# A change to a kernel

A Trainium2 kernel in raw Bass. Each change is traced through the code before it is run; then its result is given, and at the end why.

## The inputs

From the reference program:

~~~python
D_MODEL = 2048
BATCH = 1
SEQ = 256
DEPTH = 2
DEC_BATCH = 1
DEC_SEQ = 32
PAST_LEN = 512
CHUNK = 64
N_META = 16
N_A = DEPTH // 2
N_B = DEPTH - N_A
A_INNER = 2 * D_MODEL
A_HEADS = 8
A_HEAD_DIM = A_INNER // A_HEADS
CONV_W = 4
B_HEADS = 16
B_HEAD_DIM = D_MODEL // B_HEADS
B_WIDTH = B_HEADS * B_HEAD_DIM
Q_BLOCK = 128
EPS = 1e-6
kernel_name = "yoco_mlstm_fox_streaming_step"
~~~

The reference program's inputs, by name, type and shape:

~~~text
x_prompt: float32 [1, 256, 2048]
x_sample: float32 [1, 32, 2048]
cache_k: float32 [1, 512, 16, 128]
cache_v: float32 [1, 512, 16, 128]
cache_logf: float32 [1, 512, 16]
state_C: float32 [1, 1, 8, 512, 512]
state_n: float32 [1, 1, 8, 512]
state_m: float32 [1, 1, 8]
state_conv: float32 [1, 1, 3, 4096]
meta_tokens: float32 [16, 2048]
a_norm_g: float32 [1, 2048]
a_w_in: float32 [1, 2048, 8192]
a_conv_w: float32 [1, 4, 4096]
a_conv_b: float32 [1, 4096]
a_wq: float32 [1, 8, 512, 512]
a_wk: float32 [1, 8, 512, 512]
a_wv: float32 [1, 8, 512, 512]
a_w_gate: float32 [1, 12288, 16]
a_b_gate: float32 [1, 16]
a_out_g: float32 [1, 8, 512]
a_skip: float32 [1, 4096]
a_w_out: float32 [1, 4096, 2048]
kv_norm_g: float32 [2048]
w_kvf: float32 [2048, 4112]
b_f: float32 [16]
k_norm_g: float32 [16, 128]
b_norm_g: float32 [1, 2048]
b_w_in: float32 [1, 2048, 4096]
q_norm_g: float32 [1, 16, 128]
b_w_out: float32 [1, 2048, 2048]
~~~

## The kernel

This version passes the check below. Parts that the changes do not touch are left out, as marked.

~~~python
from contextlib import ExitStack
import concourse.bass as bass
from concourse import mybir
F32 = mybir.dt.float32
F32R = mybir.dt.float32r
ALU = mybir.AluOpType
ACT = mybir.ActivationFunctionType
AX = mybir.AxisListType
P = 128
D = 2048
KD = D // P
HEADS = 8
HD = 512
HT = HD // P
INNER = HEADS * HD
META, SEQ, DEC, PAST = 16, 256, 32, 512
TP = META + SEQ
T = TP + DEC
TILES = [(0, 128), (128, 128), (256, T - 256)]
TAIL = T - 256
# ... lines 21 to 23 left out
EPS = 1e-6
NEG = -1e30
SLOTS = 4
CW = 256
GRP = 4
# ... lines 29 to 32 left out
CONV_N = XW - PAD
class Count:
    def __init__(self, a, b=0, loop=0):
        self.a, self.b, self.loop = a, b, loop
    def __add__(self, k):
        return Count(self.a + k, self.b, self.loop)
    def times(self, k):
        return Count(self.a * k, self.b * k, self.loop)
    def turn(self, n):
        assert self.b % n == 0
        return self.a % n
    def rounds(self, n):
        assert self.b % n == 0
        return Count(self.a // n, self.b // n, self.loop)
    @property
    def value(self):
        return self.loop * self.b + self.a if self.b else self.a
def wait(eng, sem, count):
    if isinstance(count, Count):
        if count.b or count.a > 0:
            eng.wait_ge(sem, count.value)
    elif count > 0:
        eng.wait_ge(sem, count)
class Own:
    def __init__(self, eng, sem, start=0):
        self.eng, self.sem, self.n = eng, sem, start
    def done(self, instruction):
        instruction.then_inc(self.sem, 1)
        self.n += 1
    def wait(self, back=0):
        self.eng.wait_ge(self.sem, self.n - back)
# ... lines 64 to 66 left out
def trunk(nc, i, o):
    whole = ExitStack()
    with whole:
        def sem(name):
            return whole.enter_context(nc.semaphore(name))
        def sb(name, shape, dt=F32, stack=whole):
            return stack.enter_context(nc.sbuf_tensor(name, shape, dt))
        acc = [whole.enter_context(nc.psum_tensor(f"acc{b}", [P, 512], F32)) for b in range(4)]
        aux = [whole.enter_context(nc.psum_tensor(f"aux{b}", [P, 512], F32)) for b in range(4)]
        ident = sb("ident", [P, P])
        ones = sb("ones", [P, P])
        xT = sb("xT", [P, KD, T])
        par = sb("par", [P, 400])
        cell = sb("cell", [1, 1])
        rstd_row = sb("rstd_row", [P, T])
# ... lines 82 to 85 left out
        SC0, GA0, GKV0, GB0, N00 = 224, 320, 336, 352, 368
        landed = [sem(f"landed{s}") for s in range(SLOTS)]
# ... lines 88 to 91 left out
        dve_own = sem("dve_own")
        act_own = sem("act_own")
        pool_own = sem("pool_own")
        def load_chunk(sp, n, src):
            s = n.turn(SLOTS)
            wait(sp, lo_made, n + (1 - SLOTS))
            sp.dma_start(raw[:, s, :, :], src.rearrange("(k p) c -> p k c", p=P)).then_inc(landed[s], 16)
        def high_part(act, n):
            s = n.turn(SLOTS)
            wait(act, landed[s], (n.rounds(SLOTS) + 1).times(16))
            wait(act, used, n + (1 - SLOTS))
            act.activation(w_hi[:, s, :, :], raw[:, s, :, :], ACT.Copy).then_inc(hi_made, 1)
        def low_part(dve, n):
            s = n.turn(SLOTS)
            wait(dve, hi_made, n + 1)
            dve.tensor_tensor(w_lo[:, s, :, :], raw[:, s, :, :], w_hi[:, s, :, :].bitcast(F32),
                              ALU.subtract).then_inc(lo_made, 1)
        def products(pe, n, tile, x_hi, x_lo, k0, first, last):
            s = n.turn(SLOTS)
            wait(pe, lo_made, n + 1)
            for m in range(2):
# ... lines 113 to 117 left out
                for k in range(4):
# ... lines 119 to 123 left out
                    mm = pe.matmul(acc[b][:, 0:width], wl, x_hi[:, k0 + k, :], start=False,
# ... lines 125 to 128 left out
        ph = whole.enter_context(ExitStack())
        xg_hi = sb("xg_hi", [P, KD, T], F32R, ph)
        xg_lo = sb("xg_lo", [P, KD, T], F32R, ph)
        q_new = sb("q_new", [P, HEADS, HT, DEC], F32, ph)
        conv_end = sb("conv_end", [P, 2, PAD, 32], F32, ph)
        gate_sum = aux[3]
# ... lines 135 to 155 stand in the diff
            own.done(dve.tensor_tensor(t, t, v, ALU.mult))
            own.wait()
            own.done(dve.tensor_scalar(t, t, -0.5, 1.5, ALU.mult, ALU.add))
# ... lines 159 to 267 stand in the diff
        kt_in = sb("kt_in", [STRIP, 2, HD], F32, ph)
        S_in = sb("S_in", [P, 576], F32, ph)
        n_in = sb("n_in", [P, HD], F32, ph)
        both = sb("both", [P, 3, P], F32R, ph)
# ... lines 272 to 276 left out
        n0 = sb("n0", [P, HT], F32, ph)
# ... lines 278 to 290 left out
        wg = sb("wg", [P, 12, 40], F32, p1)
# ... lines 292 to 316 left out
        row = {name: sb(f"row_{name}", [HEADS, T], F32, pg) for name in
# ... lines 318 to 387 left out
        def state_turns(ahead, chunk, event, head0):
# ... lines 389 to 419 left out
                chunk("o", Count(LAST - 1), n, j, tile)
                side(END_OUT, j, Count(LAST))
            for n, j, tile in last_out_steps:
# ... lines 423 to 428 stand in the diff
                    col = h.times(HD) + CW * (j // 4)
                    src = i["a_w_in"][0, 512 * (j % 4):512 * (j % 4 + 1), bass.ds(col.value, CW)]
                    load_chunk(sp, n, src)
                def qkv_load(n, h, j):
                    w = (i["a_wq"], i["a_wk"], i["a_wv"])[j // 2]
                    src = w[0].rearrange("h r c -> (h r) c")[bass.ds(h.times(HD).value, HD),
                                                             CW * (j % 2):CW * (j % 2 + 1)]
                    load_chunk(sp, n, src)
                def z_load(n, h, j):
                    col = h.times(HD) + (INNER + CW * (j // 4))
# ... lines 439 to 446 stand in the diff
                            xm_load(n, h + 1, j)
                        else:
                            qkv_load(n, h, j - 8)
# ... lines 450 to 467 left out
            def _(act):
                def convolved(h, m):
                    wait(act, conv_made, h.times(HT) + (m + 1))
# ... lines 471 to 475 left out
                    wait(act, silu_made, h.times(HT) + (m + 1))
                    act.activation(xc_hi[:, m, :], xc[:, m, :], ACT.Copy).then_inc(xc_made, 1)
                def by_token(h, pieces=range(2, 8)):
                    for k in pieces:
                        u = h.times(8) + k
                        wait(act, post_ready, u + 1)
                        dst, stored = ((k_tok, k_stored), (v_tok, v_stored))[(k - 2) // 3]
# ... lines 483 to 486 left out
                        act.activation(dst[0:n, t, :], aux[u.turn(2)][0:n, :],
                                       ACT.Copy).then_inc(post_free[u.turn(2)], 1)
                def take_qkv(h, n, j, tile):
                    for m in range(2):
                        u = tile + m
                        src = acc[u.turn(4)]
                        wait(act, used, n + 1)
                        d = 2 * (j % 2) + m
                        dst = (q_T, k_T, v_T)[(j - 8) // 2]
                        if dst is q_T:
                            act.activation(q_new[:, h.value, d, :], src[:, TP:T], ACT.Copy)
                        act.activation(dst[:, d, :], src[:, 0:T], ACT.Copy,
                                       scale=HD ** -0.5 if dst is k_T else 1.0).then_inc(acc_free[u.turn(4)], 1)
                def turn(h, first=False):
                    for n, j, tile in mix_steps(h):
                        high_part(act, n + 2)
                        if 1 <= j < 5:
                            convolved(h, j - 1)
                        if 4 <= j < 7 and not first:
# ... lines 506 to 515 stand in the diff
                h = Count(LAST)
                for n, j, tile in last_z[:4]:
                    high_part(act, n + 2)
# ... lines 519 to 521 left out
                for n, j, tile in last_qkv:
                    high_part(act, n + 2)
                    take_qkv(h, n, j, tile)
                def rows_1():
                    act.wait_ge(g_dve, 1)
                    act.activation(row["e"][:, :], row["abs"][:, :], ACT.Exp, scale=-1.0).then_inc(g_act, 1)
                    act.wait_ge(g_act, 1)
                    act.activation(row["l"][:, :], row["e"][:, :], ACT.Ln, bias=1.0).then_inc(g_act, 1)
                def rows_2():
                    act.wait_ge(g_dve, 2)
                    act.dma_start(m_dram, spread[0:8, :]).then_inc(g_neg, 16)
                    act.activation(turned_rows[32:40, :], row["m"][:, :], ACT.Exp, scale=-1.0).then_inc(g_act, 1)
# ... lines 534 to 537 left out
                    act.activation(spread[32:40, TP:T], spread[0:8, TP:T], ACT.Exp, bias=m0[:, 0:1]).then_inc(g_act, 1)
                    act.wait_ge(g_act, 6)
                    act.dma_start(a_dram, spread[32:40, TP:T]).then_inc(g_decay, 16)
                    for s, (t0, t1) in enumerate(TAILS):
                        act.activation(strip_rows[:, s, :].rearrange("p (r c) -> p r c", c=32),
                                       turned_rows[:, t0:t1].unsqueeze(1).to_broadcast([P, 3, 32]), ACT.Copy).then_inc(g_act, 1)
# ... lines 544 to 553 left out
                def exps(h):
                    wait(act, exp_in, h + 1)
                    for t, c0, c1, n in ((0, 0, T, P), (1, T, SP0, P), (3, SP0, SS0, STRIP), (4, SS0, SS0 + TAIL, STRIP)):
                        ins = act.activation(Dm[0:n, c0:c1], Dm[0:n, c0:c1], ACT.Exp,
                                             bias=cols[0:n, t, bass.ds((h + U_COL).value, 1)])
                    ins.then_inc(exp_made, 1)
                def high_values(h):
                    wait(act, kv_landed, (h + 1).times(KV_LOADS))
                    wait(act, b_ready, h.times(USES))
                    act.activation(v_hi[:, :, :], v_in[:, :, :].bitcast(F32), ACT.Copy).then_inc(v_hi_made, 1)
                def high_tails(h):
                    act.activation(vt[:, :, :], vt_in[:, :, :], ACT.Copy).then_inc(vt_hi_made, 1)
                def high_keys(h):
                    for t in range(2):
                        ins = act.activation(k_hi[:, t, :], k_in[:, t, :].bitcast(F32), ACT.Copy,
                                             scale=cols[:, t, bass.ds((h + WP_COL).value, 1)])
                    ins.then_inc(k_hi_made, 1)
                def high_key_tails(h):
                    for s, col in enumerate((WP_COL, WS_COL)):
                        ins = act.activation(kt[:, s, :], kt_in[:, s, :], ACT.Copy,
                                             scale=cols[0:STRIP, 3 + s, bass.ds((h + col).value, 1)])
                    ins.then_inc(kt_hi_made, 1)
                def high_pairs(h):
                    wait(act, p_made, h + 1)
                    act.activation(P_hi[:, 0:SP0], Dm[:, 0:SP0], ACT.Copy)
                    act.activation(P_hi[0:STRIP, SP0:SS0 + TAIL], Dm[0:STRIP, SP0:SS0 + TAIL],
                                   ACT.Copy).then_inc(p_hi_made, 1)
# ... lines 581 to 590 left out
                def inverse_norm(h):
                    wait(act, var_ready, h + 1)
                    act.activation(st[:, 5, :], st[:, 4, :], ACT.Ln).then_inc(ln_made, 1)
                    wait(act, ln_made, h + 1)
                    act.activation(st[:, 6, :], st[:, 5, :], ACT.Exp, scale=-0.5).then_inc(exp_y, 1)
                def take_state(h, d):
# ... lines 597 to 599 left out
                    act.activation(C_out[:, d % 2, :], aux[u.turn(3)][:, :], ACT.Copy).then_inc(b_free[u.turn(3)], 1)
                def high_hz(h, m):
                    wait(act, gated, h.times(HT) + (m + 1))
                    act.activation(hz_hi[:, m, :], zs[:, m, :], ACT.Copy).then_inc(hz_hi_made, 1)
# ... lines 604 to 626 left out
                def ahead(n):
                    high_part(act, n + 2)
# ... lines 629 to 633 left out
                        act.dma_start(a_row[:, :, :], a_dram.unsqueeze(0).to_broadcast([P, HEADS, DEC])).then_inc(g_decay, 16)
                        high_values(Count(0))
                        high_tails(Count(0))
# ... lines 637 to 650 stand in the diff
                        u = tile + (m - m0)
                        wait(dve, used, n + 1)
                        dve.tensor_tensor(xm[:, m, PAD:PAD + TP], acc[u.turn(4)][:, 0:TP], rstd_row[:, 0:TP], ALU.mult)
                        dve.tensor_tensor(xm[:, m, XW - DEC:XW], acc[u.turn(4)][:, TP:T], rstd_row[:, TP:T],
                                          ALU.mult).then_inc(acc_free[u.turn(4)], 1)
                    wait(dve, acc_free[u.turn(4)], u.rounds(4) + 1)
                    tiles = bass.ds((h.times(HT) + m0).value, 2)
                    state = par[:, SC0:SC0 + 96].rearrange("p (j m) -> p m j", m=32)
                    end = conv_end[:, :, :, :].rearrange("p s j m -> p s m j")
                    dve.tensor_copy(end[:, 0, tiles, :], xm[:, m0:m0 + 2, TP:TP + PAD])
                    dve.tensor_copy(end[:, 1, tiles, :], xm[:, m0:m0 + 2, XW - PAD:XW])
                    own.done(dve.tensor_copy(xm[:, m0:m0 + 2, PAD + TP:PAD + TP + PAD], state[:, tiles, :]))
                def convolve(h, m):
                    own.wait()
                    tile = h.times(HT) + m
                    for j in range(CONV):
                        w = par[:, bass.ds((tile + (CONV_W0 + 32 * j)).value, 1)]
                        if j == 0:
                            b = par[:, bass.ds((tile + CONV_B0).value, 1)]
                            ins = dve.tensor_scalar(cv[:, m, :], xm[:, m, 0:CONV_N], w, b, ALU.mult, ALU.add)
                        else:
                            ins = dve.scalar_tensor_tensor(cv[:, m, :], xm[:, m, j:j + CONV_N], w, cv[:, m, :],
                                                           ALU.mult, ALU.add)
                        if j < CONV - 1:
                            own.done(ins)
                            own.wait()
                    ins.then_inc(conv_made, 1)
                def finish(h, m):
                    wait(dve, xc_made, h.times(HT) + (m + 1))
# ... lines 680 to 687 left out
                    dve.tensor_tensor(xc_lo[:, m, :], xc[:, m, :], xc_hi[:, m, :].bitcast(F32),
                                      ALU.subtract).then_inc(qkv_ready, 1)
                def gate_weights(h):
                    wait(dve, wg_landed, (h + 1).times(48))
                    wait(dve, post_ready, h.times(8))
                    dve.tensor_copy(wg[:, :, 0:8], wg_in[:, :, 0:8])
                    dve.tensor_copy(wg[:, :, 32:40], wg_in[:, :, 8:16]).then_inc(wg_ready, 1)
                def take_pairs(h):
# ... lines 696 to 699 left out
                    dve.tensor_copy(S_st[:, T:480], aux[1][:, 0:T - P])
                    dve.tensor_copy(S_st[0:TAIL, 480:528], aux[1][0:TAIL, T - P:T - P + TAIL])\
                       .then_inc(post_free[1], 1)
# ... lines 703 to 708 stand in the diff
                            convolve(h + 1, j - 8)
                        if j == 2 and not first:
                            gate_weights(h + -1)
                        if j == 3:
                            take_xm(h + 1, 0, n, tile)
                        if j == 4 and not first:
# ... lines 715 to 728 stand in the diff
                def take_z(n, m0, tile):
                    for m in (m0, m0 + 1):
                        u = tile + (m - m0)
                        wait(dve, used, n + 1)
                        dve.tensor_tensor(zs[:, m, :], acc[u.turn(4)][:, 0:T], rstd_row[:, :],
# ... lines 734 to 746 left out
                def masks():
                    dve.wait_ge(g_mask, 10)
                    for r in (32, 64):
                        dve.tensor_copy(mask[r:r + 32, SP0:SS0 + TAIL], mask[0:32, SP0:SS0 + TAIL]).then_inc(g_mask, 1)
# ... lines 751 to 841 left out
                def low_pairs(h):
# ... lines 843 to 845 left out
                    low = P_hi[32:64, SP0:SS0 + TAIL]
                    dve.tensor_tensor(low, Dm[32:64, SP0:SS0 + TAIL], low.bitcast(F32),
                                      ALU.subtract).then_inc(p_lo_made, 1)
                def low_values(h):
# ... lines 850 to 852 left out
                    low = vt[64:96, :, :]
# ... lines 854 to 860 left out
                def low_key_tails(h):
                    wait(dve, kt_hi_made, h + 1)
                    for s, col in enumerate((WP_COL, WS_COL)):
                        low = kt[32:64, s, :]
                        ins = dve.scalar_tensor_tensor(low, kt_in[32:64, s, :],
# ... lines 866 to 868 left out
                def norm(h):
                    wait(dve, den_ready, h + 1)
                    for t, (_, n) in enumerate(TILES):
                        ins = dve.tensor_copy(st[0:n, 0, t:t + 1], aux[3][0:n, 2 * t:2 * t + 1])
# ... lines 873 to 930 left out
                def event(h, e):
# ... lines 932 to 952 left out
                    elif e[0] == "X":
# ... lines 954 to 958 left out
                        wait(dve, hz_ready, (h + 1).times(HT))
# ... lines 960 to 971 left out
            def _(pe):
# ... lines 973 to 1000 left out
                def x_products(n, j, tile):
                    products(pe, n, tile, xg_hi, xg_lo, 4 * (j % 4), j % 4 == 0, j % 4 == 3)
                def qkv_products(h, n, j, tile):
                    wait(pe, qkv_ready, (h + 1).times(HT))
                    x = (xc_hi, xc_lo) if j < 12 else (xm_hi, xm_lo)
                    products(pe, n, tile, *x, 0, True, True)
                def turn(h, first=False):
                    for n, j, tile in mix_steps(h):
                        if 4 <= j < 8 and not first:
                            post(h + -1, (2 * j - 8, 2 * j - 7))
                        if j < 8:
# ... lines 1012 to 1022 stand in the diff
                for n, j, tile in last_z[:4]:
                    post(Count(LAST - 1), (2 * j, 2 * j + 1))
                    x_products(n, j, tile)
                for n, j, tile in last_qkv:
                    qkv_products(Count(LAST), n, j, tile)
                for n, j, tile in last_z[4:]:
# ... lines 1029 to 1032 left out
                    x_products(n, j, tile)
# ... lines 1034 to 1119 left out
                def chunk(kind, h, n, j, tile):
                    if kind == "z":
                        x_products(n, j, tile)
                    else:
                        wait(pe, hz_ready, (h + 1).times(HT))
                        products(pe, n, tile, hz_hi, hz_lo, 0, True, True)
                def head0(j):
                    if j == 0:
                        turn_rows()
                state_turns(lambda n: None, chunk, event, head0)
# ... lines 1130 to 1136 stand in the diff
                        pool.dma_start(wg_in[:, 4 * g:4 * g + 4, :], gate_rows[g, h.value]).then_inc(wg_landed, 16)
                def store_pairs(h):
                    wait(pool, post_free[0], h.times(4) + 1)
                    wait(pool, post_free[1], h.times(4) + 1)
                    settled(own, cell[:, :])
                    pool.dma_start(pair_dram[h.value], S_st[:, 0:480]).then_inc(pair_stored, 16)
                    for s, r0 in enumerate((0, 16)):
                        pool.dma_start(tail_dram[h.value, :, s, :], S_st[r0:r0 + 32, 480:528]).then_inc(pair_stored, 16)
                def store_tokens(h):
# ... lines 1146 to 1148 left out
                    for src, dst, strips, stored in ((k_tok, k_dram, kt_dram, k_stored), (v_tok, v_dram, vt_dram, v_stored)):
                        pool.dma_start(dst[h.value].rearrange("(t p) c -> p t c", p=P), src[:, 0:2, :]).then_inc(stored, 16)
                        for s, r0 in enumerate((0, 16)):
                            pool.dma_start(strips[h.value, :, s, :], src[r0:r0 + 32, 2, :]).then_inc(stored, 16)
# ... lines 1153 to 1156 left out
                def masks():
                    for k, (parts, c0, c1, stop) in enumerate([(P, 0, T, TP), (P, T, 480, 480 - DEC)]):
# ... lines 1159 to 1161 left out
                        pool.affine_select(out=m, in_=m, compare_op=ALU.is_ge, fill=NEG, base=0,
                                           pattern=[[1, c1 - c0]], channel_multiplier=-1).then_inc(g_mask, 1)
# ... lines 1164 to 1166 left out
                    pool.memset(mask[0:32, SP0:SS0 + TAIL], 0.0).then_inc(g_mask, 1)
                    pool.wait_ge(g_mask, 7)
                    pool.affine_select(out=mask[0:32, SP0:SP0 + TAIL], in_=mask[0:32, SP0:SP0 + TAIL], compare_op=ALU.is_ge,
                                       fill=NEG, base=0, pattern=[[1, TAIL]], channel_multiplier=-1).then_inc(g_mask, 1)
                    pool.affine_select(out=mask[0:32, SS0:SS0 + TAIL], in_=mask[0:32, SS0:SS0 + TAIL], compare_op=ALU.is_ge,
                                       fill=NEG, base=-16, pattern=[[1, TAIL]], channel_multiplier=-1).then_inc(g_mask, 1)
                    pool.wait_ge(g_mask, 9)
                    pool.memset(mask[0:32, SP0 + 16:SP0 + TAIL], NEG).then_inc(g_mask, 1)
                    pool.wait_ge(g_mask, 10)
                def turn(h, first=False):
                    if not first:
                        wait(pool, wg_ready, h)
                        settled(own, cell[:, :])
                        gates_in(h)
                    wait(pool, qkv_ready, h.times(HT) + HT)
                    settled(own, cell[:, :])
                    pool.dma_start(s_dram[h.value], skipped[:, :, :]).then_inc(skip_stored, 16)
                    if not first:
# ... lines 1185 to 1190 stand in the diff
                for k in range(1, LAST):
                    turn(Count(k))
                turn(Count(LAST))
                def key_load(h):
                    for src, dst in ((v_dram, v_in), (k_dram, k_in)):
                        pool.dma_start(dst[:, :, :].bitcast(F32), src[h.value].rearrange("(t p) c -> p t c", p=P))\
# ... lines 1197 to 1202 left out
                def S_load(h):
                    pool.dma_start(S_in[:, 0:480], pair_dram[h.value]).then_inc(S_landed, 16)
# ... lines 1205 to 1207 left out
                def n_load(h):
                    pool.dma_start(n_in[64:65, :], i["state_n"][0, 0, h.value].unsqueeze(0)).then_inc(n_landed, 16)
# ... lines 1210 to 1327 left out
        def fox_load(sp, n, g, j):
# ... lines 1329 to 1331 left out
            else:
                row = (g + -1).times(HD)
# ... lines 1334 to 1337 left out
        with nc.Block() as block:
# ... lines 1339 to 1355 left out
            def _(sp):
                for j in range(SLOTS, 16):
                    kv_chunk_load(sp, Count(C_OUT + j), Count(0), j)
                for k in range(1, GROUPS):
                    g = Count(k)
                    for n, j, _ in steps(g):
                        kv_chunk_load(sp, n, g, j)
                for j in range(SLOTS):
                    fox_load(sp, Count(C_FOX + j), Count(0), j)
                for b in range(3):
                    sp.wait_ge(t_free[b], 3 * GROUPS)
                store_values(sp, Count(GROUPS - 1), last_out)
            @block.gpsimd
            def _(pool):
# ... lines 1370 to 1374 left out
                def gk_load(g):
                    src = i["k_norm_g"][bass.ds(g.times(GRP).value, GRP), :].rearrange("h d -> (h d)")
# ... lines 1377 to 1381 left out
                pool.affine_select(out=tri[:, :], in_=tri[:, :], compare_op=ALU.is_ge, fill=NEG, base=0,
                                   pattern=[[-1, P]], channel_multiplier=1).then_inc(fox_masks, 1)
# ... lines 1384 to 1473 left out
                def inverse_rms():
                    act.wait_ge(v_made, 1)
                    act.activation(ntmp[:, 1, :], ntmp[:, 0, :], ACT.Ln).then_inc(n_ln, 1)
                    act.wait_ge(n_ln, 1)
                    act.activation(rstd_row[:, :], ntmp[:, 1, :], ACT.Exp, scale=-0.5).then_inc(n_exp, 1)
# ... lines 1479 to 1483 left out
                def squares(k0):
                    for k in range(k0, k0 + 4):
                        if k >= 2:
                            act.wait_ge(x_sum, k - 1)
                        act.activation(sq[:, k % 2, :], xT[:, k, :], ACT.Square).then_inc(x_sq, 1)
                def high_x(k0):
                    for k in range(k0, k0 + 4):
                        act.activation(xk_hi[:, k, :], xT[:, k, :], ACT.Copy,
                                       scale=par[:, GKV0 + k:GKV0 + k + 1]).then_inc(xk_hi_made, 1)
# ... lines 1493 to 1505 left out
                def step(ins):
                    own.done(ins)
                    own.wait()
# ... lines 1509 to 1580 left out
                    step(dve.tensor_copy(r["low"], aux[3][32:32 + BH, 0:T]))
# ... lines 1582 to 1604 left out
                def low_x(k0):
                    for k in range(k0, k0 + 4):
                        dve.wait_ge(xk_hi_made, k + 1)
                        dve.scalar_tensor_tensor(xk_lo[:, k, :], xT[:, k, :], par[:, GKV0 + k:GKV0 + k + 1],
                                                 xk_hi[:, k, :].bitcast(F32), ALU.mult, ALU.subtract).then_inc(xk_lo_made, 1)
# ... lines 1610 to 1764 left out
            def _(sp):
                for j in range(SLOTS, 16):
                    fox_load(sp, Count(C_FOX + j), Count(0), j)
                for k in range(1, GROUPS):
                    g = Count(k)
                    for n, j, _ in steps(g):
                        fox_load(sp, n, g, j)
                for n, j, _ in last_steps:
                    fox_load(sp, n, Count(GROUPS), j)
# ... lines 1774 to 1872 left out
                        exps(g, "S" + e[1])
                    elif e[0] == "T":
                        take_probs(g, e)
                def high_x(k0):
                    for k in range(k0, k0 + 4):
                        act.activation(xb_hi[:, k, :], xT[:, k, META:T], ACT.Copy,
                                       scale=par[:, GB0 + k:GB0 + k + 1]).then_inc(xb_hi_made, 1)
# ... lines 1880 to 1906 left out
                def step(ins):
                    own.done(ins)
                    own.wait()
# ... lines 1910 to 1996 left out
                def low_x(k0):
                    for k in range(k0, k0 + 4):
                        dve.wait_ge(xb_hi_made, k + 1)
                        dve.scalar_tensor_tensor(xb_lo[:, k, :], xT[:, k, META:T], par[:, GB0 + k:GB0 + k + 1],
                                                 xb_hi[:, k, :].bitcast(F32), ALU.mult, ALU.subtract).then_inc(xb_lo_made, 1)
# ... lines 2002 to 2165 left out
            def _(pe):
                for u, t, t0, n, c in units:
                    if u >= 4:
                        pe.wait_ge(y_free[u % 4], u // 4)
                    for k in range(4):
                        mm = pe.transpose(acc[u % 4][0:n, k * P:(k + 1) * P], xT[:, 4 * c + k, META + t0:META + t0 + n],
                                          ident[:, :])
                    mm.then_inc(y_ready, 1)
            @block.vector
            def _(dve):
                for u, t, t0, n, c in units:
                    if u % 2 == 0:
                        dve.wait_ge(y_ready, u + 1)
                        dve.tensor_copy(y_tok[0:n, t, c * 512:(c + 1) * 512], acc[u % 4][0:n, :]).then_inc(y_free[u % 4], 1)
            @block.scalar
            def _(act):
                for u, t, t0, n, c in units:
                    if u % 2:
                        act.wait_ge(y_ready, u + 1)
                        act.activation(y_tok[0:n, t, c * 512:(c + 1) * 512], acc[u % 4][0:n, :], ACT.Copy)\
                           .then_inc(y_free[u % 4], 1)
            @block.sync
            def _(sp):
                for u, t, t0, n, c in units:
                    sp.wait_ge(y_free[u % 4], u // 4 + 1)
                    cut = slice(c * 512, (c + 1) * 512)
                    dst = o["y_prompt"][0, t0:t0 + n, cut] if t < 2 else o["y_sample"][0, :, cut]
                    sp.dma_start(dst, y_tok[0:n, t, cut]).then_inc(y_stored, 16)
                sp.wait_ge(y_stored, 16 * len(units))
# ... lines 2195 to 2200 left out
    ins = {name: nc.dram_tensor(f"in_{name}", arrays[f"in_{name}"].shape, F32, kind="ExternalInput").ap()
           for name in INPUTS}
# ... lines 2203 to 2217 left out
~~~

## The check

Each version is built for the chip and then run in the instruction-level simulator with its race detector on. The run must end, and the outputs must be finite and agree with the reference within bounds. A version can fail by a data race, a semaphore race, a deadlock, NaN or inf, wrong values, a read of memory that it has not written, or a refusal by the build. The simulator fills memory that was never written with NaN and refuses most reads of bytes that still belong to an earlier tile.

## Change 1, to the kernel above

~~~diff
--- before.py
+++ after.py
@@ -135,21 +135,14 @@
         U_COL, EM_COL, WP_COL, WS_COL = 0, 32, 64, 96
         STRIP = 96
         SP0, SS0 = 480, 528
-        p0 = ExitStack()
-        x_tok = sb("x_tok", [P, 3, D], F32, p0)
-        sq_junk = sb("sq_junk", [P, D], F32, p0)
-        rows = sb("rows", [P, 4, P], F32, p0)
-        small = sb("small", [P, 8, 3], F32, p0)
-        diag = sb("diag", [P, 3, P], F32, p0)
-        p0.close()
-        x_in, par_in = sem("x_in"), sem("par_in")
+        x_in = [sem(f"x_in{b}") for b in range(2)]
+        gain_in, par_in = sem("gain_in"), sem("par_in")
         id_zero, id_set = sem("id_zero"), sem("id_set")
         turned, taken = sem("turned"), sem("taken")
         par_turned, par_taken = sem("par_turned"), sem("par_taken")
-        x_hi_made = sem("x_hi_made")
-        ss_ready, mean_ready, ln_ready = sem("ss_ready"), sem("mean_ready"), sem("ln_ready")
-        diag_ready, bcast_ready = sem("diag_ready"), sem("bcast_ready")
-        prep_done = sem("prep_done")
+        x_hi_made, x_lo_made = sem("x_hi_made"), sem("x_lo_made")
+        rms_dve, rms_act = sem("rms_dve"), sem("rms_act")
+        bcast_ready = sem("bcast_ready")
         def newton(dve, own, y, v, t):
             own.done(dve.tensor_tensor(t, y, y, ALU.mult))
             own.wait()
@@ -159,109 +152,16 @@
             own.wait()
             own.done(dve.tensor_tensor(y, y, t, ALU.mult))
             own.wait()
-        with nc.Block() as block:
-            @block.sync
-            def _(sp):
-                for j in range(SLOTS):
-                    load_chunk(sp, Count(j), i["a_w_in"][0, 512 * j:512 * (j + 1), 0:CW])
-            @block.scalar
-            def _(act):
-                act.dma_start(x_tok[0:META, 0, :], i["meta_tokens"]).then_inc(x_in, 16)
-                act.dma_start(x_tok[META:P, 0, :], i["x_prompt"][0, 0:112, :]).then_inc(x_in, 16)
-                act.dma_start(x_tok[:, 1, :], i["x_prompt"][0, 112:240, :]).then_inc(x_in, 16)
-                act.dma_start(x_tok[0:16, 2, :], i["x_prompt"][0, 240:256, :]).then_inc(x_in, 16)
-                act.dma_start(x_tok[16:TAIL, 2, :], i["x_sample"][0]).then_inc(x_in, 16)
-                own = Own(act, act_own)
-                act.wait_ge(x_in, 80)
-                act.wait_ge(prep_done, 1)
-                for t, (_, n) in enumerate(TILES):
-                    own.done(act.activation(sq_junk[0:n, :], x_tok[0:n, t, :], ACT.Square,
-                                            accum_out=small[0:n, 0, t:t + 1]))
-                    own.wait()
-                act.activation(small[:, 1, :], small[:, 0, :], ACT.Copy, scale=1.0 / D).then_inc(ss_ready, 1)
-                act.wait_ge(mean_ready, 1)
-                own.done(act.activation(small[:, 3, :], small[:, 2, :], ACT.Ln))
-                own.wait()
-                act.activation(small[:, 4, :], small[:, 3, :], ACT.Exp, scale=-0.5).then_inc(ln_ready, 1)
-                act.wait_ge(par_taken, 1)
-                for k in range(KD):
-                    act.wait_ge(taken, k + 1)
-                    act.activation(xg_hi[:, k, :], xT[:, k, :], ACT.Copy,
-                                   scale=par[:, GA0 + k:GA0 + k + 1]).then_inc(x_hi_made, 1)
-            @block.gpsimd
-            def _(pool):
-                for r, (name, src) in enumerate([
-                        ("conv_w", i["a_conv_w"][0].rearrange("j (m p) -> j m p", p=P)),
-                        ("conv_b", i["a_conv_b"].rearrange("a (m p) -> (a m) p", p=P)),
-                        ("skip", i["a_skip"].rearrange("a (m p) -> (a m) p", p=P)),
-                        ("out_g", i["a_out_g"][0].rearrange("h (m p) -> h m p", p=P)),
-                        ("state", i["state_conv"][0, 0].rearrange("j (m p) -> j m p", p=P)),
-                        ("a_norm", i["a_norm_g"].rearrange("a (m p) -> (a m) p", p=P)),
-                        ("kv_norm", i["kv_norm_g"].rearrange("(m p) -> m p", p=P)),
-                        ("b_norm", i["b_norm_g"].rearrange("a (m p) -> (a m) p", p=P)),
-                        ("n0", i["state_n"][0, 0].rearrange("h (m p) -> h m p", p=P))]):
-                    tile, row, count = [(0, 0, 128), (1, 0, 32), (1, 32, 32), (1, 64, 32), (2, 0, 96),
-                                        (3, 0, 16), (3, 16, 16), (3, 32, 16), (3, 48, 32)][r]
-                    if len(src.shape) == 3:
-                        src = src.rearrange("a b c -> (a b) c")
-                    pool.dma_start(rows[row:row + count, tile, :], src).then_inc(par_in, 16)
-                pool.memset(cell[:, :], 0.0).then_inc(pool_own, 1)
-                pool.memset(ident[:, :], 0.0).then_inc(id_zero, 1)
-                pool.wait_ge(id_zero, 1)
-                pool.affine_select(out=ident[:, :], in_=ident[:, :], compare_op=ALU.not_equal, fill=1.0,
-                                   base=0, pattern=[[-1, P]], channel_multiplier=1).then_inc(id_set, 1)
-            @block.tensor
-            def _(pe):
-                pe.wait_ge(id_set, 1)
-                pe.wait_ge(x_in, 80)
-                for k in range(KD):
-                    if k >= 4:
-                        pe.wait_ge(taken, k - 3)
-                    for t, (t0, n) in enumerate(TILES):
-                        mm = pe.transpose(acc[k % 4][:, t0:t0 + n], x_tok[0:n, t, k * P:(k + 1) * P],
-                                          ident[0:n, 0:n])
-                    mm.then_inc(turned, 1)
-                    if k == 1:
-                        pe.wait_ge(par_in, 16 * 9)
-                        for r, (c0, n) in enumerate([(0, 128), (128, 96), (224, 96), (320, 80)]):
-                            mm = pe.transpose(aux[0][:, c0:c0 + n], rows[0:n, r, :], ident[0:n, 0:n])
-                        mm.then_inc(par_turned, 1)
-                pe.wait_ge(diag_ready, 1)
-                for t, (t0, n) in enumerate(TILES):
-                    mm = pe.matmul(aux[1][:, t0:t0 + n], ones[0:n, :], diag[0:n, t, 0:n], start=True, stop=True)
-                mm.then_inc(bcast_ready, 1)
-            @block.vector
-            def _(dve):
-                own = Own(dve, dve_own)
-                dve.memset(small[:, :, :], 1.0).then_inc(prep_done, 1)
-                own.done(dve.memset(ones[:, :], 1.0))
-                def low(k):
-                    dve.wait_ge(x_hi_made, k + 1)
-                    dve.scalar_tensor_tensor(xg_lo[:, k, :], xT[:, k, :], par[:, GA0 + k:GA0 + k + 1],
-                                             xg_hi[:, k, :].bitcast(F32), ALU.mult, ALU.subtract)
-                for k in range(KD):
-                    dve.wait_ge(turned, k + 1)
-                    dve.tensor_copy(xT[:, k, :], acc[k % 4][:, 0:T]).then_inc(taken, 1)
-                    if k == 1:
-                        dve.wait_ge(par_turned, 1)
-                        dve.tensor_copy(par[:, :], aux[0][:, 0:400]).then_inc(par_taken, 1)
-                dve.wait_ge(ss_ready, 1)
-                dve.tensor_scalar(small[:, 2, :], small[:, 1, :], EPS, None, ALU.add).then_inc(mean_ready, 1)
-                dve.wait_ge(par_taken, 1)
-                dve.wait_ge(ln_ready, 1)
-                dve.wait_ge(mean_ready, 1)
-                newton(dve, own, small[:, 4, :], small[:, 2, :], small[:, 5, :])
-                dve.wait_ge(id_set, 1)
-                for t, (_, n) in enumerate(TILES):
-                    ins = dve.tensor_scalar(diag[0:n, t, :], ident[0:n, :], small[0:n, 4, t:t + 1], None, ALU.mult)
-                ins.then_inc(diag_ready, 1)
-                dve.wait_ge(taken, KD)
-                for k in range(KD):
-                    low(k)
-                dve.wait_ge(bcast_ready, 1)
-                own.done(dve.tensor_copy(rstd_row[:, :], aux[1][:, 0:T]))
-                own.wait()
-        own_dve0 = 1 + 4 + 1
+        START = (0, 4, 1, 5, 2, 6, 3, 7)
+        TURN0, BESIDE0 = range(0, 6), {0: range(6, 9), 1: range(9, 12), 2: range(12, 14), 3: range(14, 16)}
+        p0 = ExitStack()
+        x_tok = sb("x_tok", [P, 3, D], F32, p0)
+        pad3 = sb("pad3", [P, 8810], F32, p0)
+        sq_junk = sb("sq_junk", [P, D], F32, p0)
+        rows = sb("rows", [P, 4, P], F32, p0)
+        small = sb("small", [P, 8, 3], F32, p0)
+        diag = sb("diag", [P, 3, P], F32, p0)
+        p0.close()
         mask = sb("mask", [P, 576], F32, ph)
         zs = sb("zs", [P, HT, T], F32, ph)
         k_in, v_in = sb("k_in", [P, 2, HD], F32R, ph), sb("v_in", [P, 2, HD], F32R, ph)
@@ -423,6 +323,15 @@
                 ahead(n)
                 chunk("o", Count(LAST), n, j, tile)
         with nc.Block() as block:
+            PARAMS = [("a_norm", i["a_norm_g"].rearrange("a (m p) -> (a m) p", p=P), 3, 0, 16),
+                      ("kv_norm", i["kv_norm_g"].rearrange("(m p) -> m p", p=P), 3, 16, 16),
+                      ("b_norm", i["b_norm_g"].rearrange("a (m p) -> (a m) p", p=P), 3, 32, 16),
+                      ("n0", i["state_n"][0, 0].rearrange("h (m p) -> (h m) p", p=P), 3, 48, 32),
+                      ("conv_w", i["a_conv_w"][0].rearrange("j (m p) -> (j m) p", p=P), 0, 0, 128),
+                      ("conv_b", i["a_conv_b"].rearrange("a (m p) -> (a m) p", p=P), 1, 0, 32),
+                      ("skip", i["a_skip"].rearrange("a (m p) -> (a m) p", p=P), 1, 32, 32),
+                      ("out_g", i["a_out_g"][0].rearrange("h (m p) -> (h m) p", p=P), 1, 64, 32),
+                      ("state", i["state_conv"][0, 0].rearrange("j (m p) -> (j m) p", p=P), 2, 0, 96)]
             @block.sync
             def _(sp):
                 def xm_load(n, h, j):
@@ -439,8 +348,12 @@
                     load_chunk(sp, n, i["a_w_in"][0, 512 * (j % 4):512 * (j % 4 + 1), bass.ds(col.value, CW)])
                 def out_load(n, h, j):
                     load_chunk(sp, n, i["a_w_out"][0, bass.ds(h.times(HD).value, HD), CW * j:CW * (j + 1)])
-                for j in range(SLOTS, 8):
-                    xm_load(Count(j), Count(0), j)
+                for r, (_, src, t, r0, n) in enumerate(PARAMS[:4]):
+                    sp.dma_start(rows[r0:r0 + n, t, :], src).then_inc(gain_in, 16)
+                for n, j in enumerate(START):
+                    if n == 1:
+                        sp.wait_ge(x_in[0], 80)
+                    xm_load(Count(n), Count(0), j)
                 def turn(h):
                     for n, j, _ in mix_steps(h):
                         if j < 8:
@@ -506,10 +419,51 @@
                             by_token(h + -1, (2 * j - 6, 2 * j - 5))
                         if j >= 8:
                             take_qkv(h, n, j, tile)
+                for b in range(2):
+                    half = slice(b * D // 2, (b + 1) * D // 2)
+                    for dst, src in ((x_tok[0:META, 0, half], i["meta_tokens"][:, half]),
+                                     (x_tok[META:P, 0, half], i["x_prompt"][0, 0:112, half]),
+                                     (x_tok[:, 1, half], i["x_prompt"][0, 112:240, half]),
+                                     (x_tok[0:16, 2, half], i["x_prompt"][0, 240:256, half]),
+                                     (x_tok[16:TAIL, 2, half], i["x_sample"][0][:, half])):
+                        act.dma_start(dst, src).then_inc(x_in[b], 16)
+                own = Own(act, act_own)
+                def high_x(ks):
+                    for k in ks:
+                        act.wait_ge(turned, k + 1)
+                        act.activation(xg_hi[:, k, :], aux[k % 3][:, 0:T], ACT.Copy,
+                                       scale=par[:, GA0 + k:GA0 + k + 1]).then_inc(x_hi_made, 1)
+                def squares(t):
+                    n = TILES[t][1]
+                    if t == 0:
+                        act.wait_ge(x_in[0], 80)
+                        act.wait_ge(x_in[1], 80)
+                        act.wait_ge(rms_dve, 1)
+                    else:
+                        own.wait()
+                    own.done(act.activation(sq_junk[0:n, :], x_tok[0:n, t, :], ACT.Square,
+                                            accum_out=small[0:n, 0, t:t + 1]))
+                def mean_squares():
+                    own.wait()
+                    act.activation(small[:, 1, :], small[:, 0, :], ACT.Copy, scale=1.0 / D).then_inc(rms_act, 1)
+                def inverse_rms():
+                    act.wait_ge(rms_dve, 2)
+                    own.done(act.activation(small[:, 3, :], small[:, 2, :], ACT.Ln))
+                    own.wait()
+                    act.activation(small[:, 4, :], small[:, 3, :], ACT.Exp, scale=-0.5).then_inc(rms_act, 1)
+                act.wait_ge(par_taken, 1)
+                high_x(range(0, 4))
                 high_part(act, Count(0))
+                high_x(range(4, 6))
                 high_part(act, Count(1))
-                for j in range(8):
-                    high_part(act, Count(j + 2))
+                for n in range(8):
+                    high_part(act, Count(n + 2))
+                    high_x(BESIDE0.get(n, ()))
+                    if n in (2, 3, 4):
+                        squares(n - 2)
+                    if n == 4:
+                        mean_squares()
+                        inverse_rms()
                 turn(Count(0), first=True)
                 for k in range(1, LAST):
                     turn(Count(k))
@@ -637,14 +591,42 @@
                 state_turns(ahead, lambda kind, h, n, j, tile: None, event, head0)
             @block.vector
             def _(dve):
-                own = Own(dve, dve_own, own_dve0)
-                own.wait()
+                own = Own(dve, dve_own)
                 def step(ins):
                     own.done(ins)
                     own.wait()
-                dve.memset(S_in[:, 0:40], 0.0)
+                dve.memset(small[:, :, :], 1.0).then_inc(rms_dve, 1)
+                own.done(dve.memset(ones[:, :], 1.0))
                 dve.memset(wg[:, :, :], 0.0)
                 dve.memset(xm[:, :, 0:PAD], 0.0).then_inc(mix_set, 1)
+                def take_x(k):
+                    dve.wait_ge(turned, k + 1)
+                    dve.tensor_copy(xT[:, k, :], aux[k % 3][:, 0:T]).then_inc(taken, 1)
+                def low_x(k):
+                    dve.wait_ge(x_hi_made, k + 1)
+                    dve.wait_ge(taken, k + 1)
+                    dve.scalar_tensor_tensor(xg_lo[:, k, :], xT[:, k, :], par[:, GA0 + k:GA0 + k + 1],
+                                             xg_hi[:, k, :].bitcast(F32), ALU.mult, ALU.subtract).then_inc(x_lo_made, 1)
+                def parts_of(ks):
+                    for k in ks:
+                        take_x(k)
+                        if k > ks[0]:
+                            low_x(k - 1)
+                    low_x(ks[-1])
+                def mean_eps():
+                    dve.wait_ge(rms_act, 1)
+                    dve.tensor_scalar(small[:, 2, :], small[:, 1, :], EPS, None, ALU.add).then_inc(rms_dve, 1)
+                def diagonals():
+                    dve.wait_ge(rms_act, 2)
+                    dve.wait_ge(rms_dve, 2)
+                    dve.wait_ge(id_set, 1)
+                    newton(dve, own, small[:, 4, :], small[:, 2, :], small[:, 5, :])
+                    for t, (_, n) in enumerate(TILES):
+                        ins = dve.tensor_scalar(diag[0:n, t, :], ident[0:n, :], small[0:n, 4, t:t + 1], None, ALU.mult)
+                    ins.then_inc(rms_dve, 1)
+                def rstd_by_row():
+                    dve.wait_ge(bcast_ready, 1)
+                    step(dve.tensor_copy(rstd_row[:, :], aux[0][:, 0:T]))
                 def take_xm(h, m0, n, tile):
                     wait(dve, qkv_ready, h.times(HT) + (m0 - 2))
                     for m in (m0, m0 + 1):
@@ -703,6 +685,8 @@
                 def turn(h, first=False):
                     for n, j, tile in mix_steps(h):
                         low_part(dve, n + 2)
+                        if first and j < HT:
+                            convolve(h, j)
                         if 2 <= j < 6:
                             finish(h, j - 2)
                         if 8 <= j < 12:
@@ -715,14 +699,28 @@
                             take_pairs(h + -1)
                         if j == 7:
                             take_xm(h + 1, 2, n, tile)
+                dve.wait_ge(par_turned, 1)
+                dve.tensor_copy(par[:, 320:400], aux[3][:, 320:400]).then_inc(par_taken, 1)
+                dve.wait_ge(par_taken, 1)
+                parts_of(range(0, 4))
                 low_part(dve, Count(0))
+                parts_of(range(4, 6))
                 low_part(dve, Count(1))
-                for j in range(8):
-                    low_part(dve, Count(j + 2))
-                    if j in (3, 7):
-                        take_xm(Count(0), 2 * (j // 4), Count(j), Count(2 * (j // 4)))
-                for m in range(HT):
-                    convolve(Count(0), m)
+                for n in range(8):
+                    low_part(dve, Count(n + 2))
+                    if n in BESIDE0:
+                        parts_of(BESIDE0[n])
+                    if n == 4:
+                        dve.wait_ge(par_turned, 2)
+                        own.done(dve.tensor_copy(par[:, 0:320], aux[1][:, 0:320]))
+                        own.wait()
+                        mean_eps()
+                    if n == 5:
+                        diagonals()
+                    if n == 6:
+                        rstd_by_row()
+                    if n > 5:
+                        take_xm(Count(0), 2 * (n - 6), Count(n), Count(2 * (n - 6)))
                 turn(Count(0), first=True)
                 for k in range(1, LAST):
                     turn(Count(k))
@@ -1012,11 +1010,46 @@
                             x_products(n, j, tile)
                         else:
                             qkv_products(h, n, j, tile)
+                def turn_x(ks):
+                    for k in ks:
+                        if k == 0:
+                            pe.wait_ge(x_in[0], 80)
+                        if k == KD // 2:
+                            pe.wait_ge(x_in[1], 80)
+                        if k >= 3:
+                            pe.wait_ge(taken, k - 2)
+                            pe.wait_ge(x_hi_made, k - 2)
+                        for t, (t0, n) in enumerate(TILES):
+                            mm = pe.transpose(aux[k % 3][:, t0:t0 + n], x_tok[0:n, t, k * P:(k + 1) * P],
+                                              ident[0:n, 0:n])
+                        mm.then_inc(turned, 1)
+                pe.wait_ge(id_set, 1)
+                pe.wait_ge(gain_in, 64)
+                pe.transpose(aux[3][:, 320:400], rows[0:80, 3, :], ident[0:80, 0:80]).then_inc(par_turned, 1)
+                turn_x(TURN0)
                 pe.wait_ge(mix_set, 1)
-                pe.matmul(gate_sum[0:40, 0:T], S_in[:, 0:40], xT[:, 0, :], start=True, stop=False,
+                pe.wait_ge(par_taken, 1)
+                pe.matmul(gate_sum[0:40, 0:T], wg[:, 0, :], xT[:, 0, :], start=True, stop=False,
                           skip_group_check=True)
-                for j in range(8):
-                    x_products(Count(j), j, Count(2 * (j // 4)))
+                for n, j in enumerate(START):
+                    if n < 2:
+                        pe.wait_ge(x_lo_made, 4)
+                    else:
+                        pe.wait_ge(x_lo_made, 4 * (j % 4 + 1))
+                    x_products(Count(n), j, Count(2 * (j // 4)))
+                    turn_x(BESIDE0.get(n, ()))
+                    if n == 3:
+                        pe.wait_ge(par_in, 16 * 5)
+                        pe.wait_ge(taken, KD)
+                        pe.wait_ge(x_hi_made, KD)
+                        for r, (c0, m) in enumerate([(0, 128), (128, 96), (224, 96)]):
+                            mm = pe.transpose(aux[1][:, c0:c0 + m], rows[0:m, r, :], ident[0:m, 0:m])
+                        mm.then_inc(par_turned, 1)
+                    if n == 5:
+                        pe.wait_ge(rms_dve, 3)
+                        for t, (t0, m) in enumerate(TILES):
+                            mm = pe.matmul(aux[0][:, t0:t0 + m], ones[0:m, :], diag[0:m, t, 0:m], start=True, stop=True)
+                        mm.then_inc(bcast_ready, 1)
                 turn(Count(0), first=True)
                 for k in range(1, LAST):
                     turn(Count(k))
@@ -1130,7 +1163,14 @@
                 pe.wait_ge(n_taken, HEADS)
             @block.gpsimd
             def _(pool):
+                pool.memset(ident[:, :], 0.0).then_inc(id_zero, 1)
+                pool.wait_ge(id_zero, 1)
+                pool.affine_select(out=ident[:, :], in_=ident[:, :], compare_op=ALU.not_equal, fill=1.0,
+                                   base=0, pattern=[[-1, P]], channel_multiplier=1).then_inc(id_set, 1)
                 gate_rows = i["a_w_gate"][0].rearrange("(g h k p) c -> g h p k c", g=3, k=HT, p=P)
+                for _, src, t, r0, n in PARAMS[4:]:
+                    pool.dma_start(rows[r0:r0 + n, t, :], src).then_inc(par_in, 16)
+                pool.memset(cell[:, :], 0.0).then_inc(pool_own, 1)
                 own = Own(pool, pool_own, 1)
                 def gates_in(h):
                     for g in range(3):
@@ -1185,6 +1225,8 @@
                         store_pairs(h + -1)
                         store_tokens(h + -1)
                 gates_in(Count(0))
+                pool.wait_ge(taken, KD)
+                pool.wait_ge(rms_act, 1)
                 small_in()
                 masks()
                 turn(Count(0), first=True)
~~~

### Trace

1. Hunks in order.
 - Setup: `x_in` becomes two semaphores; `gain_in`, `rms_dve`, `rms_act` and `x_lo_made` appear. The first block is removed. The `p0` tiles gain `pad3` and are still closed at once, so they alias what follows (`mask`, `zs`, `k_in`...).
 - `PARAMS` table; sync makes the four `gain_in` loads, then weights in `START` order.
 - Scalar: x loads in halves, `high_x` reading `aux[k % 3]`, squares, mean, inverse root.
 - Vector: `Own` from 0, `S_in` memset gone, `take_x`, `low_x`, diagonals, rstd; `convolve` moves into the first turn.
 - Tensor: `turn_x` on aux[0..2], parameter transposes in aux[3] and aux[1], gate seed from `wg`, broadcast into aux[0].
 - Pool: ident, five parameter loads, `cell`, and waits on `taken` and `rms_act`.

2. DMA counts. Each half has five loads, so `x_in[b]` reaches 80, and k=8 starts at column 1024, the second half's first. `gain_in`: 4 loads, 64. `par_in`: 5 loads, 80. Tile 3 holds 16+16+16+32 = 80 rows, matching `rows[0:80, 3, :]`; tiles 0, 1 and 2 hold 128, 96 and 96. All agree with the full 16 per DMA that the Trainium skill's DMA page requires.

3. Can the parameter start hang? Pool sets `id_set`; PE transposes to aux[3][:, 320:400]; DVE copies and raises `par_taken`; ACT waits on it before `high_x`. Nothing earlier on DVE waits on PE. The gate matmul has `start=True` on bank aux[3], which clears bits and overwrites 0:304; `pe.wait_ge(par_taken, 1)` comes before it, so the copy has left the bank.

4. The transposes. k=0,1,2 need only `x_in[0]`. k=3 reuses aux[0] after `taken` 1 and `x_hi_made` 1; k=5 needs 3 of each; k=8 needs 6; k=15 needs 13. Both readers of the old bank are waited for. DVE's `parts_of(range(6, 9))` runs take 6, take 7, low 6, take 8, low 7, low 8; low 6 needs only ACT's `x_hi_made` 7 and DVE's own `taken` 7. ACT's `high_x` waits only on `turned`. No cycle.

5. Is ACT beside DVE on one bank safe? `act.activation(xg_hi[:, k, :], aux[k % 3][:, 0:T], ...)` and `dve.tensor_copy(xT[:, k, :], aux[k % 3][:, 0:T])` both wait only on `turned >= k + 1`; neither orders the other. The PSUM page says two engines on one bank and quadrant collide on silicon, reads against reads included. This is a real exposure on the chip. As data, both only read, so neither value depends on the order; whether the check's detector flags two reads is not in the printed text. This stays open as the main doubt.

6. Chunk pipeline, start. ACT: `high_x` 0..3, `high_part(0)`, `high_x` 4..5, `high_part(1)`; DVE mirrors it. PE at n=0 needs `lo_made` 1 and `x_lo_made` 4, both issued before DVE waits on later transposes (6..8). Sync's chunk 4 waits `lo_made` 1. At n=2, `high_part(4)` waits `used` 1, given by PE's chunk 0.

7. Middle and end. n=2 is j=1, `x_lo_made` 8; n=4 is j=2, 12; n=6 is j=3, 16. Each is the last k of its group of four. j=0 and 4 share k 0..3 but use acc 0,1 and acc 2,3, so interleaving leaves accumulation groups in separate banks. Chunk 6 finishes acc 0,1 and chunk 7 finishes acc 2,3, matching `take_xm(Count(0), 2 * (n - 6), ...)` with its `used` 7 and 8.

8. RMS chain: DVE memset gives `rms_dve` 1; ACT squares at n=2,3,4 use `own.wait()` between them; `rms_act` 1; DVE at n=4 gives `rms_dve` 2; ACT gives `rms_act` 2; diagonals at n=5 give 3; PE after chunk 5 broadcasts; DVE at n=6 copies. Is there a loop? At n=4 DVE waits `par_turned` 2, which PE raises after chunk 3, needing `taken` 16, `x_hi_made` 16 and `lo_made` 4, all earlier. At n=5 DVE's `low_part(7)` needs `high_part(7)`, which needs `used` 4. Closed. aux[1] and aux[0] are rewritten only after both counts reach KD.

9. `Own` on DVE: `ones` 1, parameter copy 1, newton 4, rstd 1, all counted from 0, so removing `own_dve0` is consistent in the printed lines. `newton` begins with explicit waits on `rms_act` 2 and `rms_dve` 2, so its inputs are complete. The DVE page warns that same-engine reads after writes need a semaphore; `low_x` waits `taken`, and the `par` copies are waited through `par_taken` and `own.wait()`. `diag` reads `small[.., 4, ..]` after newton's final wait.

10. `wg` replaces `S_in` as zeros: shape [P, 40] in both. The `wg` memset precedes the `xm` memset that raises `mix_set`, on one strict FIFO queue, and PE waits on it. xT[:, 0, :] is covered by the `taken` 3 wait of k=5. Overwriting `wg` in `gate_weights(0)` follows DVE's `used` waits, behind that matmul.

11. Aliasing. x_tok is 24576 B. `mask` 2304, `zs` 4864, `k_in`+`v_in` 8192, `kt_in` 4096, `S_in` 2304, `n_in` 2048 end at 23808, and `both` spans the rest. Pool's `masks()` waits `taken` KD (all transposes read) and `rms_act` 1 (`mean_squares` follows `own.wait()` after squares(2)), so x_tok is dead. `zs` and `k_in` are written much later.

12. pad3 is 35240 B, so `sq_junk`, `rows`, `small` and `diag` sit from about 59,800 to about 71,700. What lies there is in omitted lines; `wg`, `xm` and `wg_in` are the early writers, and their offsets cannot be formed. The pad suggests placement clear of them but does not prove it.

13. `convolve(h, j)` in the first turn: at j=2 conv 2 precedes finish 0, whose `xc_made` comes from ACT's j=1. At j=3 `take_xm(h + 1, 0, ...)` overwrites xm 0,1 after finish 0 and 1, with its `qkv_ready` 2 wait. xm 2,3 are replaced at j=7, after finish 3 at j=5. Operands stay legal: no GpSimd or DMA access to PSUM, and no second PSUM input.

14. Weighing: no cycle, no missing count and no unordered write is found in printed lines. The riskiest new access is the shared read of `aux[k % 3]`; its reuse is closed by `pe.wait_ge(x_hi_made, k - 2)` beside the `taken` wait, while the read-read bank conflict stays a risk, followed by the unseen aliasing past pad3. The forecast is a pass, with a race as the likeliest alternative.

Verdict before the run: it passes the check (chance of passing: 64 in 100).

### Result

The version failed with a data race.

~~~text
PsumBankConflict: PSUM bank conflict (core 0): Activation READ(aux0) and the earlier DVE READ(aux0) both use PSUM bank 4, partitions 0-31, and nothing orders them: the earlier instruction is DVE instruction #6 and engine Activation is only synchronized with DVE instructions through #5.
Prior Instruction I-2309 : DVE TensorCopy wait:S[turned]>=1 out=[dt.float32@xT_set:[[4864, 128], [1, 304]]] in=[dt.float32@aux0_set:[[512, 128], [1, 304]]]  update:S[taken]++1
Current Instruction I-555 : ACT Activation wait:S[turned]>=1 out=[dt.float32r@xg_hi_set:[[4864, 128], [1, 304]]] in=[dt.float32@aux0_set:[[512, 128], [1, 304]], 0, dt.float32@par_set+320:[[400, 128], [1, 1]], 0] func=ActivationFunctionType.Copy  update:S[x_hi_made]++1
~~~

## Trying a fix

Step 5 names this shared read: the message pairs DVE's I-2309 with ACT's I-555, both behind `turned` 1, on aux0, bank 4. A repair must order ACT after DVE's copy. `taken` already counts those copies, and `turn_x` waits for both readers, so one wait suffices.

~~~diff
--- before.py
+++ after.py
@@ -432,4 +432,5 @@
                     for k in ks:
                         act.wait_ge(turned, k + 1)
+                        act.wait_ge(taken, k + 1)
                         act.activation(xg_hi[:, k, :], aux[k % 3][:, 0:T], ACT.Copy,
                                        scale=par[:, GA0 + k:GA0 + k + 1]).then_inc(x_hi_made, 1)
~~~

ACT's read of bank k % 3 now follows DVE's copy, and the next copy from that bank follows a transpose that waits for `x_hi_made`. The new wait closes no cycle: `take_x(k)` precedes `low_x(k)` in every `parts_of` call and needs only earlier `x_hi_made` counts. No count or space changes. The run stopped very early, so aliasing past `pad3` or a fault in the left-out lines may still show. Chance of passing: 66 in 100.

The patched version passed the check.

The run confirms that the added `taken` wait removes the conflict and that no later fault shows in this check; the patched version was not run on a chip. The patch cures the fault and keeps the read from PSUM, giving up the overlap of the two reads of one bank and ACT's freedom to read first. The try's "A repair must order ACT after DVE's copy" is too strict: either order of the two reads ends the conflict, and this patch takes one. Its "needs only earlier `x_hi_made` counts" is too short: `take_x(k)` also waits for `turned`, and from k = 4 it stands behind a `low_part`, whose `hi_made` count ACT raises before it reaches `high_x` for that k. No cycle follows. The `turned` wait beside it is now redundant, since `take_x` raises `taken` after waiting for the same count.

## Why change 1 failed

The rule that decides the case is in the Trainium skill's PSUM page: two engines must not use one bank and quadrant at once, reads against reads included. Before the change, ACT waited for `taken` and read `xT` in SBUF, so DVE alone read those x banks.

On a chip the two reads can collide where they overlap in time (this kernel was not run there): with the two streams overlapping, the page measured ScalarE-read against VectorE-read raising `PSUM_COLLISION` on 20/20 executes, readers mostly getting wrong data.

The trace in hindsight. Step 5 found the exact pair and gave the page's rule, then left it as a doubt: "whether the check's detector flags two reads is not in the printed text". The printed check does not name PSUM bank conflicts, but it does run a race detector. With no order printed between the two reads and the page including reads against reads, the step should have ended in a failure.

Its sentence that "neither value depends on the order" is also false for the chip, since the page says colliding readers mostly get wrong data.

Step 14 kept the conflict as a risk and still forecast a pass. The line it named for the reuse, `pe.wait_ge(x_hi_made, k - 2)`, together with the `taken` wait orders PE's next write after both reads; it says nothing about one read against the other. Step 4 is correct about that reuse.

The aliasing doubt of step 12 named no proven fault; the patched version leaves `pad3` as it was and passed.

To carry over. When a change lets two different engines access one PSUM bank and quadrant, as by moving a source from an SBUF copy to the bank it was copied from, check that something orders the two accesses, because ScalarE and VectorE reads of one bank and quadrant conflict too.
